# A change to a kernel

A Trainium2 kernel in raw Bass. Each change is traced through the code before it is run; then its result is given, and at the end why.

## The inputs

From the reference program:

~~~python
D_MODEL = 1024
BATCH = 1
SEQ = 256
DEPTH = 1
D_MIX = D_MODEL
C_CONV = D_MIX // 4
C_POOL = D_MIX // 4
C_ATTN = D_MIX - C_CONV - C_POOL
DIFF_HEADS = 4
DIFF_HEAD_DIM = C_ATTN // (2 * DIFF_HEADS)
CONV_WIDTH = 31
POOL_WINDOWS = (2, 4, 8, 16)
POOL_GROUP = C_POOL // len(POOL_WINDOWS)
N_IN = 2 * C_CONV + C_POOL + 3 * C_ATTN
N_EXPERT_GROUPS = 4
EXPERTS_PER_GROUP = 4
N_EXPERTS = N_EXPERT_GROUPS * EXPERTS_PER_GROUP
D_EXPERT = D_MODEL // 4
MOE_TOP_K = 2
ATTN_BLOCK = 128
NORM_EPS = 1e-6
DEPTH_2 = 2
HEAD_DIM = 64
A_Q_HEADS = 8
A_KV_HEADS = 2
WINDOW = 128
B_HEADS = 8
WIN_ROWS = 8
WIN_COLS = 16
QCOLS = 16
KCOLS = QCOLS + WIN_COLS
C_Q_HEADS = 8
C_KV_HEADS = 2
A_Q = A_Q_HEADS * HEAD_DIM
A_KV = A_KV_HEADS * HEAD_DIM
B_W = B_HEADS * HEAD_DIM
C_Q = C_Q_HEADS * HEAD_DIM
C_KV = C_KV_HEADS * HEAD_DIM
BRANCH_WIDTH = A_Q
N_BRANCH = 3
IN_SIZES = (A_Q, A_KV, A_KV, B_W, B_W, B_W, C_Q, C_KV, C_KV, N_BRANCH * D_MODEL)
D_FF = 2816
META = 16
BLOCK = 128
def setup_inputs(seed=0):
    out = dict(first_inputs(seed))
    for name, value in second_inputs(seed + 1).items():
        if name != "x":
            out[name + "_2"] = value
    return out
def setup_inputs(seed=0):
    import zlib
    import numpy as np
    out = dict(_drawn_inputs(seed))
    spreads = {}
    factors = {'conv_b': 3.695,
     'conv_ln_g': 4.726,
     'conv_ln_b': 7.047,
     'conv_pw_b': 3.74,
     'pool_scale': 3.844,
     'q_norm_g': 4.844,
     'k_norm_g': 4.341,
     'router_g_b': 8.0,
     'router_e_b': 8.0,
     'ffn1_norm_2': 6.122,
     'mix_norm_2': 8.0,
     'sink_a_2': 8.0,
     'rpb_b_2': 6.469,
     'qnorm_c_2': 8.0,
     'knorm_c_2': 8.0,
     'ffn2_norm_2': 6.295,
     'final_norm_2': 2.726}
    for name, (base, spread) in spreads.items():
        noise = np.random.default_rng([zlib.crc32(name.encode()), seed]).standard_normal(out[name].shape)
        drawn = base * np.exp(spread * noise) if base else spread * noise
        out[name] = __import__('jax').numpy.asarray(drawn.astype(out[name].dtype))
    for name, factor in factors.items():
        out[name] = (out[name] * factor).astype(out[name].dtype)
    return out
~~~

## The kernel

This version passes the check below. Parts that the changes do not touch are left out, as marked.

~~~python
from contextlib import ExitStack
import numpy as np
import concourse.bass as bass
from concourse import mybir
F32 = mybir.dt.float32
F32R = mybir.dt.float32r
I32 = mybir.dt.int32
ALU = mybir.AluOpType
ACT = mybir.ActivationFunctionType
AX = mybir.AxisListType
P = 128
D = 1024
KD = D // P
SEQ = 256
META = 16
L = SEQ + META
EPS = 1e-6
LAYERS = 2
HD = 64
FF = 2816
FT = FF // P
HEADS1 = 4
MOE_T = 4096 // P
# ... lines 24 to 29 stand in the diff
IN1, OUT1 = 18, 8
MOE_C = 2 * MOE_HALF + MOE_HALF * KD // BLK
# ... lines 32 to 34 left out
QKV_T, GATE_T = 24, 24
BRANCH_C, OUT_C = 3 * 4 * KD // BLK, KD
LAYER_C = 2 * FFN_C + QKV_T + GATE_T + BRANCH_C + OUT_C
CHUNKS = B1_CHUNKS + LAYERS * LAYER_C
# ... lines 39 to 41 left out
OUTS = B1_OUTS + LAYERS * LAYER_O
R_KA, R_KC, R_KB, R_QA, R_QC, R_QB = 0, 1, 2, 6, 10, 14
QKV_ORDER = ([("kA", 0), ("kC", 0)] + [("kB", t) for t in range(4)] + [("v", t) for t in range(6)]
# ... lines 45 to 57 stand in the diff
CASTC_IN_LAYER = 1 + QKV_EVENT_LIST.index(("castC", 0))
IN1_ORDER = ([("q", 0), ("k", 0), ("q", 1), ("k", 1), ("v", 0), ("v", 1), ("a", 0), ("g", 0), ("a", 1), ("g", 1),
              ("q", 2), ("k", 2), ("q", 3), ("k", 3), ("v", 2), ("v", 3), ("p", 0), ("p", 1)])
IN1_AT = {e: c for c, e in enumerate(IN1_ORDER)}
KEYS_A, KEYS_B = (4, 5, 0, 1), (2, 3, 6, 7)
MISC = ["stat", "sum0", "spread0", "spread1", "v0", "conv", "conv_mean", "conv_var", "sum1", "conv_spread",
        "spread2", "spread3", "v1", "pointwise"]
MISC_AT = {e: i for i, e in enumerate(MISC)}
B1_EVENTS = [("router", 0), ("gates_turn", 0)] + [("gates_cast", e) for e in range(8)]
B1E = {e: i for i, e in enumerate(B1_EVENTS)}
B1_AUX = len(B1_EVENTS)
# ... lines 69 to 73 left out
BRANCH_AT = {e: u for u, e in enumerate(BRANCH_ORDER)}
def pair_tiles(p):
    typ, t = p // 4, p % 4
    return typ, t, (R_QA, R_QB, R_QC)[typ] + t, (R_KA, R_KB + t, R_KC)[typ]
def v_column(typ, t, b):
# ... lines 79 to 85 stand in the diff
C_QN1 = C_PS + 2
C_SUB = C_QN1 + 2
C_LAM = C_SUB + 1
C_RB = C_LAM + 4
C_FIRST = C_RB + 20
# ... lines 91 to 98 stand in the diff
NM = M_MA + 3 * L
class Count:
    def __init__(self, start=0):
        self.n, self.term, self.stack = start, 0, []
    def up(self, k=1):
        self.n += k
        return k
# ... lines 106 to 116 left out
def build(nc, stream, xT, cols, mats, b1mats, rpbz, u_rows, out):
    with ExitStack() as ctx:
        def sb(name, shape, dt=F32):
            return ctx.enter_context(nc.sbuf_tensor(name, shape, dt))
        def sem(name):
            return ctx.enter_context(nc.semaphore(name))
# ... lines 123 to 130 left out
        qk = sb("qk", [P, 18, L])
        G = sb("G", [P, GATE_T, L])
# ... lines 133 to 138 left out
        col = sb("col", [P, NC])
        mat = sb("mat", [P, NM])
        small = sb("small", [P, 256])
        router_w = sb("router_w", [P, KD, 20])
        PS = ctx.enter_context(nc.psum_tensor("PS", [P, 8, 512], F32))
# ... lines 144 to 165 left out
        Sm = G[:, 21, :]
# ... lines 167 to 178 left out
        late = mat[:, M_TAB:M_TAB + 7 * L]
# ... lines 180 to 189 left out
        conv_ms, conv_rs = small[:, 184:186], small[:, 186:188]
        qk_gain = small[:, 188:190]
# ... lines 192 to 197 stand in the diff
        chunk_used = sem("chunk_used")
        out_free = sem("out_free")
        aux_out, aux_free = sem("aux_out"), sem("aux_free")
        h_landed = [sem(f"h_landed{i}") for i in range(4)]
        cols_landed, consts_landed = sem("cols_landed"), sem("consts_landed")
        warm_ready, x_squared = sem("warm_ready"), sem("x_squared")
        x_hi_done, x_lo_done = sem("x_hi_done"), sem("x_lo_done")
        squares_summed, rstd_done = sem("squares_summed"), sem("rstd_done")
# ... lines 206 to 211 stand in the diff
            sem("probs_ready"), sem("turned0_out"), sem("turned1_out"), sem("probsT_act"), sem("probsT_dve"))
        m_scores_out, m_logits_ready, m_exp_done, m_rden_ready, m_probs_ready, m_turned_out, m_probsT = (
# ... lines 214 to 222 left out
        half_summed, ones_landed = sem("half_summed"), sem("ones_landed")
# ... lines 224 to 241 left out
        dve_step, act_step, pool_step = sem("dve_step"), sem("act_step"), sem("pool_step")
# ... lines 243 to 275 left out
        def pair_hi(act, l, p):
            act.wait_ge(pv_out, l * PAIRS + p + 1)
            act.activation(a_hi[:, p, 0:SEQ], PS[:, 7, 0:SEQ], ACT.Copy).then_inc(o_hi_done, 1)
        def m_out(a, m):
            return a[:, 4 * m:4 * m + 4, SEQ:L], PS[:, 6, 0:64].rearrange("p (t i) -> p t i", t=4)
        def m_hi(act, l, m):
            act.wait_ge(m_pv_out, l * 3 + m + 1)
            to, of = m_out(a_hi, m)
            act.activation(to, of, ACT.Copy).then_inc(m_hi_done, 1)
        def sig(act, ob, l, k, nt):
            j = BRANCH_ORDER[k][1] * KD + BRANCH_ORDER[k][0]
            act.wait_ge(out_free, ob + (FFN_UP + KD + QKV_T + j + 1))
            act.activation(G[:, j, 0:nt], G[:, j, 0:nt], ACT.Sigmoid).then_inc(gate_sig, 1)
# ... lines 289 to 303 left out
        def _(sp):
            sp.dma_start(h[:, 0:2, :], xT[:, 0:2, :]).then_inc(h_landed[0], 16)
            sp.dma_start(col[:, :], cols).then_inc(cols_landed, 16)
            sp.dma_start(raw[:, 0, :], stream[0]).then_inc(raw_landed[0], 16)
            for i in range(1, 4):
# ... lines 309 to 321 stand in the diff
            sp.dma_start(Gf[:, 2048:4096], b1mats[:, 3328:5376]).then_inc(conv_w_landed, 16)
            sp.dma_start(bB[:, 0:1024], b1mats[:, 2048:3072]).then_inc(pool_consts_landed, 16)
            sp.dma_start(late[:, 1648:1904], b1mats[:, 3072:3328]).then_inc(pool_consts_landed, 16)
            for n in range(3 * RING, IN1 - 2):
                reload(n, n % RING)
            sp.wait_ge(setup_done, 1)
            sp.wait_ge(conv_input, 1)
            sp.dma_start(u_rows[0], U[:, 0, :]).then_inc(u_stored[0], 16)
            reload(IN1 - 2, (IN1 - 2) % RING)
            sp.wait_ge(conv_input, 2)
            sp.dma_start(u_rows[1], U[:, 1, :]).then_inc(u_stored[1], 16)
            for i in range(2):
                sp.wait_ge(u_stored[i], 16)
                for s in range(4):
                    src = bass.AP(u_rows.tensor, i * P * UW_T + s, [[UW_T, 32], [32 * UW_T, 4], [1, TAP_T]])
                    sp.dma_start(U4[i][32 * s:32 * s + 32, :, :], src).then_inc(taps_landed[i], 16)
# ... lines 338 to 340 left out
            sp.wait_ge(chunk_used, IN1 + OUT1 - 1)
            sp.dma_start(late, mats[:, M_TAB:]).then_inc(tables_landed, 16)
            with sp.Fori(8, STREAM // RING) as i:
# ... lines 344 to 347 left out
            for j in range(KD // 2):
                sp.wait_ge(out_ready, j + 1)
                sp.dma_start(out[:, 2 * j:2 * j + 2, :], qk[:, 2 * j:2 * j + 2, 0:SEQ]).then_inc(stored, 16)
            sp.wait_ge(stored, 16 * (KD // 2))
        @block.scalar
        def _(act):
            def split_hi(n, slot):
# ... lines 355 to 361 left out
                act.activation(w_hi[:, slot, :], raw[:, slot, :], ACT.Copy).then_inc(hi_done, 1)
            def norm_hi(v, m, o, n_tok=L):
                act.wait_ge(out_free, o + 1)
                act.activation(x_hi[:, m, 0:n_tok], h[:, m, 0:n_tok], ACT.Copy,
                               scale=col[:, bass.ds(C_G + v * KD + m, 1)]).then_inc(x_hi_done, 1)
            ff = Count()
            def ffn_up(c0, slot0, o, tiles, n_tok, one_split=False):
# ... lines 369 to 372 left out
                def turn(c, o, f, first):
                    for s in range(4):
# ... lines 375 to 380 left out
                        if s % 2 == 1 and not (first and s == 1 and one_split):
                            act.wait_ge(out_free, o + s)
# ... lines 383 to 410 left out
            def head_tile(c):
# ... lines 412 to 414 left out
                act.activation(qk[:, t, 0:SEQ], PS[:, c % 2, 0:SEQ], ACT.Copy).then_inc(qk_raw, 1)
                act.activation(head_sq[:, t % 4, :], PS[:, c % 2, 0:SEQ], ACT.Square).then_inc(in_free[c % 2], 1)
            def values_out(j):
                e = f"v{j}"
                act.wait_ge(misc_out, MISC_AT[e] + 1)
                act.activation(v1[:, :, 2 * j * P:2 * (j + 1) * P], PS[:, misc_bank(e), 0:512].rearrange("p (k c) -> p k c", k=2),
                               ACT.Copy).then_inc(misc_free[misc_bank(e) % 2], 1)
# ... lines 422 to 428 left out
            def probs1_out(hd):
                act.wait_ge(turned1_done, hd + 1)
                for m in range(2):
                    at = 6 * P * (hd % 2) + 3 * P * m
                    act.activation(PT[:, at:at + 3 * P], PS[:, pair_bank(hd, m), 0:3 * P], ACT.Copy).then_inc(probs1_copied, 1)
# ... lines 434 to 444 left out
            def conv_gates(i):
                c = IN1_AT["g", i]
                act.wait_ge(in_free[c % 2], in_bank_uses(c))
                act.activation(qk[:, 12 + i, 0:SEQ], qk[:, 12 + i, 0:SEQ], ACT.Sigmoid).then_inc(conv_gate, 1)
# ... lines 449 to 477 left out
            def h_square(m):
                act.wait_ge(out_free, m + 1)
# ... lines 480 to 540 left out
            act.activation(rstd[:, 0:SEQ], PS[:, 7, 0:SEQ], ACT.Copy).then_inc(rstd_done, 1)
# ... lines 542 to 546 left out
            act.wait_ge(out_free, OUT1 + 1)
            act.activation(S_sb[:, 0, 0, 0:SEQ], S_sb[:, 0, 0, 0:SEQ], ACT.Silu).then_inc(act_done, 1)
            act.wait_ge(aux_out, B1E["gates_turn", 0] + 1)
            act.activation(gates_T, PS[0:48, 5, 0:SEQ], ACT.Copy).then_inc(gates_hi, 1)
            split_hi(IN1 + OUT1 + 5, (IN1 + OUT1 + 5) % RING)
            def gates_out(half):
                for e in range(4 * half, 4 * half + 4):
                    k = B1E["gates_cast", e]
                    act.wait_ge(aux_out, k + 1)
                    act.activation(gates_bc[:, 2 * e:2 * e + 2, :], PS[:, 4 + k % 4, 0:512].rearrange("p (u t) -> p u t", u=2),
                                   ACT.Copy).then_inc(aux_free, 1)
# ... lines 558 to 565 left out
            def final_gain(m):
                act.wait_ge(out_free, OUTS - KD + m + 1)
                if m == KD - 1:
                    act.activation(S_sb[:, 0, 0, 0:SEQ], h[:, m, 0:SEQ], ACT.Square).then_inc(h_squared, 1)
                act.activation(qk[:, m, 0:SEQ], h[:, m, 0:SEQ], ACT.Copy,
                               scale=col[:, C_G + 8 * KD + m:C_G + 8 * KD + m + 1]).then_inc(final_gained, 1)
            for l in range(LAYERS):
                nt, units = tokens(l), meta_units(l)
                cb = l * LAYER_C + B1_CHUNKS
                ob = l * LAYER_O + B1_OUTS
                sl, bk = B2S, 0
# ... lines 577 to 588 stand in the diff
                    i = 4 * (p % 2) + 2 * b + qt
                    tile = S4[:, p % 2, b, qt, 0:L]
                    act.wait_ge(logits_ready, l * 48 + 4 * p + 2 * b + qt + 1)
                    act.activation(tile, tile, ACT.Exp, scale=-1.0, bias=minp[:, i:i + 1],
                                   accum_out=sump[:, i:i + 1]).then_inc(exp_done, nexp.up())
                def turned0(p):
                    act.wait_ge(turned0_out, l * PAIRS + p + 1)
                    act.activation(PT_b[0], PS[:, 6, 0:512], ACT.Copy).then_inc(probsT_act, 1)
                def m_exp(m):
# ... lines 598 to 603 left out
                    if m == 0:
                        act.activation(summ[:, 1:2], minm[:, 0:1], ACT.Exp,
                                       bias=col[:, bass.ds(l * 9 + (C_SINK + 8), 1)]).then_inc(m_exp_done, 1)
                def m_turned(m):
                    act.wait_ge(m_turned_out, l * 3 + m + 1)
                    if m == 1:
                        act.activation(PTm[0:META, 0:192], PS[0:META, 6, 0:192], ACT.Copy).then_inc(m_probsT, 2)
                        return
                    act.activation(PTm, PS[:, 6, 0:256], ACT.Copy).then_inc(m_probsT, 1)
                    act.activation(PTm2[0:META, :], PS[0:META, 6, 256:384], ACT.Copy).then_inc(m_probsT, 1)
# ... lines 614 to 617 left out
                def meta_queries(m):
                    if m == 2:
                        act.wait_ge(roped, l * 10 + 10)
                    act.activation(q_meta[:, m // 2, :].rearrange("p (t i) -> p t i", t=4),
                                   qk[:, (R_QA, None, R_QC)[m]:(R_QA, None, R_QC)[m] + 4, SEQ:L], ACT.Copy).then_inc(q_meta_done, 1)
                act.wait_ge(roped, l * 10 + 5)
                if units:
                    meta_queries(0)
                for s in range(PAIRS + 1):
# ... lines 627 to 643 left out
                    if s < 4:
                        for b in range(2):
                            i = 4 * (s % 2) + 2 * b
                            act.activation(snkp[:, i:i + 2], minp[:, i:i + 2], ACT.Exp,
                                           bias=col[:, bass.ds(l * 9 + (C_SINK + s + 4 * b), 1)]).then_inc(exp_done, nexp.up())
# ... lines 649 to 659 left out
                def mixed_hi(m):
                    act.wait_ge(mixed_ready, l * KD + m + 1)
                    act.activation(a_hi[:, 12 + m, 0:nt], S_sb[:, m % 2, 0, 0:nt], ACT.Copy).then_inc(mix_hi_done, 1)
# ... lines 663 to 682 left out
        def _(pe):
            ax = Count()
            def aux_begin():
                k = ax.n
                if not (isinstance(ax.now, int) and k < 4):
                    pe.wait_ge(aux_free, ax.now - 3)
                return 4 + k % 4
            def aux_end(mm):
                mm.then_inc(aux_out, ax.up())
# ... lines 692 to 703 left out
            def chunk8(n, slot, o, bk, n_tok, xh, xl, ready=None, lag=4, within=None):
                pe.wait_ge(lo_done, n + 1)
                if not isinstance(o, int) or o >= lag:
                    pe.wait_ge(out_free, o - (lag - 1))
# ... lines 708 to 715 left out
            def stat(v):
# ... lines 717 to 732 left out
            def down(cb, slot0, ob, bk0, kt, n_tok, abase, beside=None):
                blk = 0
                for m in range(KD):
                    for k in range(kt):
# ... lines 737 to 739 left out
                        if k == 0:
                            pe.wait_ge(out_free, ob + (m - 3))
# ... lines 742 to 763 left out
            def first_stat():
                pe.wait_ge(ones_landed, 16)
# ... lines 766 to 895 left out
            def beside_in(c):
                if c == 2:
                    first_stat()
                if c == 4:
                    pe.wait_ge(consts_landed, 16)
# ... lines 901 to 970 left out
            def router(k):
                pe.wait_ge(out_free, k + 1)
# ... lines 973 to 1007 left out
            def beside_first_turn(s):
# ... lines 1009 to 1014 left out
                if s == 3:
# ... lines 1016 to 1020 left out
                    pe.wait_ge(aux_free, B1E["gates_turn", 0] + 1)
# ... lines 1022 to 1030 left out
            for half in range(2):
# ... lines 1032 to 1034 left out
                     MOE_HALF, SEQ, ab, beside=None if half else (lambda m: gates_cast(1) if m == 1 else None))
                cb += MOE_C
# ... lines 1037 to 1043 stand in the diff
                ob = l * LAYER_O + B1_OUTS
                sl, bk = B2S, B2B
# ... lines 1046 to 1050 left out
                for t, (kind, i) in enumerate(QKV_ORDER):
                    chunk8(cb + (c + t), (sl + c + t) % RING, ob + (o + t), (bk + o + t) % 4, nt if kind[0] == "q" else L, x_hi, x_lo,
                           (x_lo_done, (l * 3 + 3) * KD) if t == 0 else None)
                    for what, i in QKV_EVENTS.get(t, []):
                        if what == "stat":
# ... lines 1056 to 1070 stand in the diff
                            pe.transpose(PS[:, b, P:2 * P], vs[:, P:2 * P], ident)
                            mm = pe.transpose(PS[0:META, b, 2 * P:3 * P], vs[:, 2 * P:L], ident)
                        elif what == "sumC":
                            pe.wait_ge(c_squared, l * 5 + 5)
                            for e in range(5):
                                mm = pe.matmul(PS[0:10, b, 0:L], mat[:, M_SEL16 + 17 * e:M_SEL16 + 17 * e + 10],
                                               G[:, e, :], start=(e == 0), stop=(e == 4))
                        else:
                            pe.wait_ge(c_rstd, l + 1)
                            for u in range(2):
                                mm = pe.matmul(PS[64 * u:64 * u + 64, b, 0:L],
                                               ident[0:10, 2 * i + u:2 * i + u + 1].to_broadcast([10, 64]),
                                               G[0:10, 9, :], start=True, stop=True)
                        aux_end(mm)
                c, o = c + QKV_T, o + QKV_T
                pe.wait_ge(out_free, ob + (o - 2))
                pe.wait_ge(aux_free, ax.now)
                pe.wait_ge(roped, l * 10 + 5)
                def scores_pair(p):
# ... lines 1090 to 1092 left out
                    if p == 8:
                        pe.wait_ge(roped, l * 10 + 10)
                    for qt in range(2):
                        for b in range(2):
                            pe.matmul(PS[:, 2 + 2 * b + qt, 0:L], qk[64 * b:64 * b + 64, rq, qt * P:(qt + 1) * P],
                                      qk[64 * b:64 * b + 64, rk, :], start=True, stop=True).then_inc(scores_out, 1)
# ... lines 1099 to 1201 left out
                for u, (m, n) in enumerate(BRANCH_ORDER):
# ... lines 1203 to 1209 left out
                    pe.wait_ge(out_free, ob + (o + u - 3))
# ... lines 1211 to 1243 left out
        def _(dve):
            st = Count()
            ax = Count()
            def step(ins):
                ins.then_inc(dve_step, st.up())
                dve.wait_ge(dve_step, st.now)
# ... lines 1250 to 1257 left out
            def aux_bank():
                dve.wait_ge(aux_out, ax.now + 1)
                return 4 + ax.n % 4
            def inverse_root(x, y, done, k, t0=None, t1=None):
                n, r = x.shape[1], x.shape[0]
                if t0 is None:
                    t0, t1 = G[0:r, 21, 0:n], G[0:r, 23, 0:n]
                    dve.wait_ge(aux_free, ax.now)
# ... lines 1266 to 1275 left out
            def mean_square(v):
                b = aux_bank()
                dve.tensor_scalar(ms, PS[:, b, 0:L], 1.0 / D, EPS, ALU.mult, ALU.add).then_inc(aux_free, ax.up())
                inverse_root(ms, rstd[:, :], rstd_done, 1)
                dve.wait_ge(rstd_done, v + 1)
            def residual(v, m, o, bk, coef, n_tok):
                dve.scalar_tensor_tensor(h[:, m, 0:n_tok], PS[:, bk, 0:n_tok], coef, h[:, m, 0:n_tok],
                                         ALU.mult, ALU.add).then_inc(out_free, 1)
                if v is not None:
                    dve.wait_ge(out_free, o + 1)
                    norm_lo(v, m)
            ff = Count()
            def ffn_up(cb, slot0, ob, bk0, tiles, n_tok, v=None, experts=None, one_split=False, beside=None):
                def finish(b, f, k):
                    dve.wait_ge(a_hi_done, ff.now + k)
                    dve.tensor_tensor(a_lo[:, bass.ds(f, 1), 0:n_tok], S_sb[:, b, 2:3, 0:n_tok],
                                      a_hi[:, bass.ds(f, 1), 0:n_tok].bitcast(F32), ALU.subtract).then_inc(a_lo_done, 1)
                def turn(c, o, i, first):
                    f = i * 2
                    for s in range(4):
# ... lines 1296 to 1306 left out
                        if s % 2 == 0:
                            if first and s == 0 and experts == 0:
                                dve.wait_ge(rstd_done, 2)
                            dve.tensor_tensor(S_sb[:, b, 0, 0:n_tok], ps, rstd[:, 0:n_tok], ALU.mult).then_inc(out_free, 1)
# ... lines 1311 to 1314 left out
                        up = S_sb[:, b, 1:2, 0:n_tok]
                        if experts is None:
                            dve.tensor_tensor(S_sb[:, b, 1, 0:n_tok], ps, scale, ALU.mult).then_inc(out_free, 1)
                        else:
                            dve.tensor_tensor(up, PS[:, (bk0 + s) % 4:(bk0 + s) % 4 + 1, 0:n_tok], scale, ALU.mult).then_inc(out_free, 1)
                        dve.wait_ge(out_free, o + (s + 1))
# ... lines 1321 to 1342 left out
            dve.memset(small[:, :], 0.0).then_inc(dve_step, st.up())
# ... lines 1344 to 1375 left out
                misc_read("stat", dve.tensor_scalar(eps_ms.unsqueeze(2), PS[:, b, L:L + 4].rearrange("p (u x) -> p u x", u=2)[:, :, 0:1],
                                                    EPS / D, EPS * EPS, ALU.mult, ALU.add))
# ... lines 1378 to 1382 left out
            def head_roots(j):
                e = f"sum{j}"
                b = misc(e)
                if j == 0:
                    dve.wait_ge(misc_free[misc_bank("stat") % 2], misc_uses("stat"))
# ... lines 1388 to 1407 left out
            def logits(hd):
# ... lines 1409 to 1411 left out
                for m in range(2):
                    b = pair_bank(hd, m)
                    for qt in range(2):
                        k, e = (qt + 1) * P, 2 * m + qt
                        dve.tensor_tensor_reduce(B1S(hd, m, qt, k), PS[:, b, qt * P:qt * P + k], alibi[:, hd, qt, 0:k],
                                                 -0.125, 3.0e38, ALU.add, ALU.min, b1c(hd, e)).then_inc(logits1_ready, 1)
# ... lines 1418 to 1468 left out
            def conv_mix_lo():
# ... lines 1470 to 1472 left out
                for i in range(2):
                    dve.scalar_tensor_tensor(a_lo[:, i, 0:SEQ], PS[:, b, i * SEQ:(i + 1) * SEQ], col[:, C_PWB + i:C_PWB + i + 1],
                                             a_hi[:, i, 0:SEQ].bitcast(F32), ALU.add, ALU.subtract).then_inc(conv_lo, 1)
# ... lines 1476 to 1483 left out
            def out1_tile(m):
# ... lines 1485 to 1488 left out
                dve.scalar_tensor_tensor(h[:, m, 0:SEQ], out1_acc(m), 1.0, h[:, m, 0:SEQ], ALU.mult, ALU.add).then_inc(out_free, 1)
                dve.wait_ge(out_free, m + 1)
# ... lines 1491 to 1584 left out
            dve.scalar_tensor_tensor(router_cols(20, 20), PS[:, b, 32:52], rs_t[:, 1:2], col[:, C_RB:C_RB + 20], ALU.mult, ALU.add)\
               .then_inc(aux_free, ax.up())
            split_lo(IN1 + OUT1 + 3, (IN1 + OUT1 + 3) % RING)
            dve.wait_ge(aux_free, ax.now)
# ... lines 1589 to 1598 left out
            def router_gates():
# ... lines 1600 to 1622 left out
                dve.tensor_tensor(gates_T[32:48, :], PS[32:48, b, 0:SEQ], gates_T[32:48, :].bitcast(F32), ALU.subtract)\
                   .then_inc(aux_free, ax.up())
                split_lo(IN1 + OUT1 + 5, (IN1 + OUT1 + 5) % RING)
                ax.up()
                dve.wait_ge(aux_free, ax.now)
            def gates_cast(half):
                ax.up(4 if half else 3)
                dve.wait_ge(aux_free, ax.now)
# ... lines 1631 to 1637 left out
            assert ax.n == B1_AUX
            dve.memset(biasB[:, :, :, SEQ:L], 0.0).then_inc(setup_done, 1)
            dve.wait_ge(tables_landed, 16)
            for l in range(LAYERS):
                nt, units = tokens(l), meta_units(l)
                cb = l * LAYER_C + B1_CHUNKS
                ob = l * LAYER_O + B1_OUTS
                sl, bk = B2S, B2B
# ... lines 1646 to 1652 stand in the diff
                        mean_square(l * 3 + 3)
                        step(dve.tensor_scalar(small[:, 68:77], col[:, bass.ds(l * 9 + C_SINK, 9)], -1.0, None, ALU.mult))
# ... lines 1655 to 1657 left out
                    dst = vstage[i % 2] if kind == "v" else qk[:, R_OF[kind] + i, 0:n]
                    if kind == "qB":
# ... lines 1660 to 1677 stand in the diff
                               .then_inc(aux_free, ax.up())
                        elif what == "sumC":
                            dve.tensor_scalar(G[0:10, 8, :], PS[0:10, b, 0:L], 1.0 / HD, EPS, ALU.mult, ALU.add)\
                               .then_inc(aux_free, ax.up())
# ... lines 1682 to 1688 stand in the diff
                nexp = Count()
                def logits_tile(p, b, qt):
                    i = 4 * (p % 2) + 2 * b + qt
                    if p < 4:
                        bias = mat[:, M_MA + qt * L:M_MA + (qt + 1) * L]
                        init = small[:, 68 + p + 4 * b:69 + p + 4 * b]
                    elif p < 8:
# ... lines 1696 to 1700 left out
                    dve.tensor_tensor_reduce(S4[:, p % 2, b, qt, 0:L], PS[:, 2 + 2 * b + qt, 0:L], bias,
                                             -1.0 if 4 <= p < 8 else -0.125, init, ALU.add, ALU.min,
# ... lines 1703 to 1732 left out
                def rden_pair(p):
                    i = 4 * (p % 2)
                    nexp.up(6 if p < 4 else 4)
                    dve.wait_ge(exp_done, l * 56 + nexp.n)
                    total = sump
                    if p < 4:
                        total = snkp
                        step(dve.tensor_tensor(snkp[:, i:i + 4], sump[:, i:i + 4], snkp[:, i:i + 4], ALU.add))
                    dve.reciprocal(denp[:, i:i + 4], total[:, i:i + 4]).then_inc(rden_ready, 1)
                def m_rden(m):
                    dve.wait_ge(m_exp_done, l * 4 + (2, 3, 4)[m])
                    if m == 0:
                        step(dve.tensor_tensor(summ[:, 0:1], summ[:, 0:1], summ[:, 1:2], ALU.add))
                    if m == 1:
                        step(dve.tensor_reduce(summ[0:48, :], Sm[0:48, 0:64].rearrange("p (t k) -> p t k", t=4), AX.X, ALU.add))
# ... lines 1748 to 1750 left out
                def turned1(p):
                    dve.wait_ge(turned1_out, l * PAIRS + p + 1)
                    dve.tensor_copy(PT_b[1], PS[:, 6, 0:512]).then_inc(probsT_dve, 1)
# ... lines 1754 to 1759 stand in the diff
                        m_logits(units[s - 1])
                    if s - 3 in units:
# ... lines 1762 to 1787 left out
                for s in range(BRANCH_C):
# ... lines 1789 to 1795 left out
                    for u in (2 * s, 2 * s + 1):
# ... lines 1797 to 1800 left out
                        dve.tensor_tensor(S_sb[:, m % 2, n, 0:nt], PS[:, (bk + o + u) % 4, 0:nt], G[:, n * KD + m, 0:nt],
                                          ALU.mult).then_inc(out_free, 1)
# ... lines 1803 to 1817 left out
            dve.tensor_scalar(ms_t.unsqueeze(2), PS[:, b, 0:4].rearrange("p (u x) -> p u x", u=2)[:, :, 0:1], 1.0 / D, EPS,
                              ALU.mult, ALU.add).then_inc(aux_free, ax.up())
            dve.wait_ge(aux_free, ax.now)
# ... lines 1821 to 1827 left out
        def _(pool):
            st = Count()
            def step(ins):
                ins.then_inc(pool_step, st.up())
                pool.wait_ge(pool_step, st.now)
            def sum_squares(o, n=KD):
                for m in range(n):
                    if o is not None:
                        pool.wait_ge(out_free, o + (m + 1))
# ... lines 1837 to 1865 left out
            for t in range(2):
# ... lines 1867 to 1869 left out
                for g in range(2 * t + 2):
                    nxt, r0 = (UW, UQ)[g % 2], 2 * w - 1
                    p0 = 64 if g == 2 * t + 1 else 0
                    step(pool.tensor_tensor(nxt[p0:P, t, r0:L], last[p0:P, t, r0:L], last[p0:P, t, r0 - w:L - w], ALU.add))
# ... lines 1874 to 1878 left out
            for m in range(1, KD - 1):
                pool.wait_ge(h_squared, m + 1)
                ins = pool.tensor_tensor(acc[:, 0:SEQ], squares[:, 0, :] if m == 1 else acc[:, 0:SEQ], squares[:, m, :], ALU.add)
# ... lines 1882 to 1886 left out
            pool.wait_ge(tables_landed, 16)
            for l in range(LAYERS):
# ... lines 1889 to 1900 stand in the diff
                        pool.wait_ge(m_rden_ready, l * 3 + m + 1)
                        if m == 1:
# ... lines 1903 to 1914 left out
                for m in range(KD):
                    total = S_sb[:, m % 2, 0, 0:nt]
                    for n in (1, 2):
                        pool.wait_ge(out_free, ro + (BRANCH_AT[m, n] + 1))
                        ins = pool.tensor_tensor(total, total, S_sb[:, m % 2, n, 0:nt], ALU.add)
# ... lines 1920 to 1924 left out
                sum_squares(ob + (LAYER_O - KD), KD if l < LAYERS - 1 else KD - 1)
def dense_mask(allowed):
    return np.where(allowed, 0.0, -1.0e30).astype(np.float32)
def by_query_tile(a):
# ... lines 1929 to 1931 left out
    return full.reshape(n, P, -1).transpose(1, 0, 2).reshape(P, -1)
def constants():
    c = np.zeros((P, NM), np.float32)
# ... lines 1935 to 1942 stand in the diff
    for t in range(4):
        c[:, M_SEL4 + 4 * t + t] = 1.0
    pos = np.concatenate([np.arange(SEQ) + META, np.arange(META)])
# ... lines 1946 to 1948 left out
    def table(dim, where):
        inv = np.float32(10000.0) ** (-np.arange(0, dim, 2, dtype=np.float32) / np.float32(dim))
        ang = (where.astype(np.float32)[None, :] * inv[:, None]).astype(np.float32)
        cos, sin = np.cos(ang), np.sin(ang)
# ... lines 1953 to 1959 stand in the diff
    band = dense_mask(band)
    c[:, M_MA:M_MA + 2 * L] = by_query_tile(band[:SEQ])
    c[:, M_MA + 2 * L:M_MA + 3 * L] = np.tile(band[SEQ:], (8, 1))
    return c
def neighbourhood_bias(rpb):
    tq = np.arange(SEQ)
# ... lines 1966 to 1970 left out
    full = np.full((LAYERS, 8, SEQ, SEQ), -1.0e30, np.float32)
    full[:, :, ok] = rpb[:, :, dr[ok], dc[ok]]
    return full.reshape(LAYERS, 8, 2, P, SEQ).transpose(0, 1, 3, 2, 4)
def block1_constants():
    c = np.zeros((P, 2048 + 512), np.float32)
    tq = np.arange(SEQ)
# ... lines 1977 to 1981 left out
    for g, win in enumerate((2, 4, 8, 16)):
# ... lines 1983 to 1988 left out
def kernel(**inputs):
# ... lines 1990 to 1995 left out
    def put(blocks):
        nonlocal at
        n = blocks.shape[0] // BLK
        stream[at:at + n] = blocks.reshape(n, BLK, P, P).transpose(0, 2, 1, 3)
        at += n
    def put_w(w):
        put(tiles(w).reshape(-1, P, P))
# ... lines 2003 to 2010 left out
    put(w[:, KEYS_B, :, :].reshape(-1, P, P))
    for half in range(2):
        es = range(8 * half, 8 * half + 8)
        for e in es:
            g, u = tiles(a["w_gate"][0, e]), tiles(a["w_up"][0, e])
            put(np.stack([g, u], 1).reshape(-1, P, P))
        put_w(a["w_down"][0, 8 * half:8 * half + 8].reshape(-1, D))
    def ffn(w_in, w_out):
        g, u = tiles(w_in[:, :FF]), tiles(w_in[:, FF:])
        put(np.stack([g, u], 1).reshape(-1, P, P))
        put_w(w_out)
    pairs = np.concatenate([np.r_[64 * t:64 * t + 64, 64 * (t + 4):64 * (t + 4) + 64] for t in range(4)])
    for l in range(LAYERS):
# ... lines 2024 to 2029 stand in the diff
        wb = [tiles(x) for x in wb]
        put(np.concatenate([wb[n][m] for m, n in BRANCH_ORDER]))
# ... lines 2032 to 2035 left out
    col = np.zeros((P, NC), f)
    def by_tile(v):
        return v.reshape(-1, P).T
    gains = [a["attn_norm_g"][0], a["ffn_norm_g"][0]]
    for l in range(LAYERS):
        gains += [a["ffn1_norm_2"][l], a["mix_norm_2"][l], a["ffn2_norm_2"][l]]
    gains.append(a["final_norm_2"])
# ... lines 2043 to 2050 stand in the diff
        col[:, at_:at_ + 2] = by_tile(a[name][0])
    col[:, C_QN1] = np.tile(a["q_norm_g"][0], 2)
    col[:, C_QN1 + 1] = np.tile(a["k_norm_g"][0], 2)
    col[:, C_SUB] = a["attn_sub_norm_g"][0]
    for k, name in enumerate(("lambda_q1", "lambda_k1", "lambda_q2", "lambda_k2")):
        col[:64, C_LAM + k] = a[name][0]
    col[:, C_RB:C_RB + 20] = np.concatenate([a["router_g_b"][0], a["router_e_b"][0]])[None, :]
    col[:, C_FIRST:C_FIRST + 4] = np.arange(4, 0, -1)[None, :]
    for e in range(16):
        col[[e, 32 + e], C_SEL + e] = 1.0
    rw = np.concatenate([a["router_g_w"][0], a["router_e_w"][0]], axis=1)
    col[:, C_RW:] = rw.reshape(KD, P, 20).transpose(1, 0, 2).reshape(P, -1)
    b1 = np.zeros((P, 2048 + 512 + 512 + 256 + 2048), f)
    b1[:, :2560] = block1_constants()
    b1[:, 2560:3072] = a["conv_pw_w"][0].reshape(2, P, 256).transpose(1, 0, 2).reshape(P, -1)
# ... lines 2066 to 2069 left out
    taps[:CONVW] = a["conv_w"][0].reshape(CONVW, 2, 4, 32)
    taps = taps.reshape(TAPS, 4, 2, 4, 32).transpose(1, 4, 2, 3, 0)
    cw = np.zeros((4, 32, 2, 4, TAPS, 32), f)
    ch = np.arange(32)
    cw[:, ch, :, :, :, ch] = taps.transpose(1, 0, 2, 3, 4)
    b1[:, 3328:5376] = cw.reshape(P, -1)
# ... lines 2076 to 2089 left out
~~~

## The check

Each version is built for the chip and then run in the instruction-level simulator with its race detector on. The run must end, and the outputs must be finite and agree with the reference within bounds. A version can fail by a data race, a semaphore race, a deadlock, NaN or inf, wrong values, a read of memory that it has not written, or a refusal by the build. The simulator fills memory that was never written with NaN and refuses most reads of bytes that still belong to an earlier tile. The race detector takes semaphore waits and drains, with what follows from them, as order. Queue order serves between TensorE's matmuls and transposes, except in the row-tile case below; on another engine it does not order a compute instruction's write after an earlier compute instruction's read, whatever the distance. It also counts as data races, when nothing orders them, two engines on one PSUM bank and 32-partition quadrant, reads included; two matmuls from different row tiles of one tiling mode into one bank and quadrant; and two Pool instructions in which different Q7 cores both read or both write the same 16 partitions, the cores being counted from each operand's start partition. A wait on an engine's compute instruction covers its earlier compute instructions. Most reads of SBUF or PSUM bytes last written under another tensor's name are refused, padding included.

## Change 1, to the kernel above

~~~diff
--- before.py
+++ after.py
@@ -24,6 +24,8 @@
 MOE_HALF = MOE_T // 2
 CONVW = 31
 LAM_INIT = 0.2
+AXIAL = np.r_[0:16, 32:48, 16:32, 48:64]
+ACROSS = (np.arange(HD) + HD // 2) % HD
 BLK = 8
 RING = 4
 AHEAD = 3
@@ -45,13 +47,16 @@
              + [("qC", t) for t in range(4)] + [("qA", t) for t in range(4)] + [("qB", t) for t in range(4)])
 R_OF = {"kA": R_KA, "kC": R_KC, "kB": R_KB, "qA": R_QA, "qC": R_QC, "qB": R_QB}
 C_TILES = [R_KC] + [R_QC + t for t in range(4)]
-QKV_EVENTS = {0: [("stat", 0)], 4: [("swapA", R_KA)], 16: [("sumC", 0)]}
+ROPE_TILES = [R_KA] + [R_QA + t for t in range(4)] + C_TILES
+ROPES = len(ROPE_TILES)
+SCALED_AT = {0: 0, 1: 1, 2: 2, 3: 3, 5: 4, 6: 5, 7: 6, 8: 7, 9: 8, 4: 9}
+SWAP_ORDER = [0, 5, 6, 7, 8, 9, 1, 2, 3, 4]
+SWAP_AT = {2: 0, 3: 5, 13: 6, 14: 7, 15: 8, 16: 9, 17: 1, 18: 2, 19: 3, 20: 4}
+ROPE_AT = {4: [0], 18: [1], 19: [2], 20: [3], 21: [4]}
+QKV_EVENTS = {0: [("stat", 0)], 16: [("sumC", 0)]}
 for _t in range(6):
     QKV_EVENTS[7 + _t] = [("v", _t)]
-for _t in range(4):
-    QKV_EVENTS[17 + _t] = [("swapA", R_QA + _t)]
-QKV_EVENTS[20] += [("castC", i) for i in range(5)]
-QKV_EVENTS[22] = [("swapC", r) for r in C_TILES]
+QKV_EVENTS[20] = [("castC", i) for i in range(5)]
 QKV_EVENT_LIST = [e for t in range(QKV_T) for e in QKV_EVENTS.get(t, [])]
 AUX_QKV = len(QKV_EVENT_LIST)
 LAYER_A = 2 + AUX_QKV
@@ -79,7 +84,7 @@
     return (2 + t if typ == 1 else (0 if typ == 0 else 1)) * P + 64 * b
 C_G = 0
 C_QN = C_G + 9 * KD
-C_SINK = C_QN + 2 * LAYERS
+C_SINK = C_QN + 4 * LAYERS
 C_CONVB = C_SINK + 9 * LAYERS
 C_LNG, C_LNB, C_PWB = C_CONVB + 2, C_CONVB + 4, C_CONVB + 6
 C_PS = C_PWB + 2
@@ -91,8 +96,8 @@
 C_SEL = C_FIRST + 4
 C_RW = C_SEL + 16
 NC = C_RW + KD * 20
-M_ID, M_ONES, M_PA, M_PC = 0, P, 2 * P, 3 * P
-M_SEL16 = 4 * P
+M_ID, M_ONES = 0, P
+M_SEL16 = 2 * P
 M_SEL4 = M_SEL16 + 9 * 17
 M_TAB = M_SEL4 + 16
 M_MA = M_TAB + 4 * L
@@ -192,6 +197,8 @@
         squares = qk[:, 0:KD, 0:SEQ]
         def router_cols(at, n):
             return S_f[:, 1664 + at:1664 + at + n]
+        def swap_tile(k):
+            return G[:, 10 + k, :]
         gates_bc = Gf[:, 0:16 * SEQ].rearrange("p (e t) -> p e t", e=16)
         raw_landed = [sem(f"raw_landed{s}") for s in range(RING)]
         hi_done, lo_done = sem("hi_done"), sem("lo_done")
@@ -206,6 +213,7 @@
         act_done, a_ready = sem("act_done"), sem("a_ready")
         a_hi_done, a_lo_done = sem("a_hi_done"), sem("a_lo_done")
         c_squared, c_rstd, roped = sem("c_squared"), sem("c_rstd"), sem("roped")
+        swapped, swap_scaled = sem("swapped"), sem("swap_scaled")
         scores_out, logits_ready, exp_done, rden_ready = (
             sem("scores_out"), sem("logits_ready"), sem("exp_done"), sem("rden_ready"))
         probs_ready, turned0_out, turned1_out, probsT_act, probsT_dve = (
@@ -309,13 +317,13 @@
                 sp.dma_start(h[:, 2 * i:2 * i + 2, :], xT[:, 2 * i:2 * i + 2, :]).then_inc(h_landed[i], 16)
             for s in range(1, RING):
                 sp.dma_start(raw[:, s, :], stream[s]).then_inc(raw_landed[s], 16)
-            sp.dma_start(mat[:, 0:M_PA], mats[:, 0:M_PA]).then_inc(ones_landed, 16)
+            sp.dma_start(mat[:, 0:M_SEL16], mats[:, 0:M_SEL16]).then_inc(ones_landed, 16)
             def reload(n, slot):
                 sp.wait_ge(lo_done, n - (RING - 1))
                 sp.dma_start(raw[:, slot, :], stream[n]).then_inc(raw_landed[slot], 16)
             for n in range(RING, 2 * RING):
                 reload(n, n % RING)
-            sp.dma_start(mat[:, M_PA:M_TAB], mats[:, M_PA:M_TAB]).then_inc(consts_landed, 16)
+            sp.dma_start(mat[:, M_SEL16:M_TAB], mats[:, M_SEL16:M_TAB]).then_inc(consts_landed, 16)
             sp.dma_start(alibi, b1mats[:, 0:2048].rearrange("p (h t k) -> p h t k", h=4, t=2)).then_inc(alibi_landed, 16)
             for n in range(2 * RING, 3 * RING):
                 reload(n, n % RING)
@@ -577,12 +585,19 @@
                 ffn_up(cb, sl, ob, FT, L)
                 down(cb + FFN_UP, (sl + FFN_UP) % RING, ob + FFN_UP, FT, l * 3 + 3)
                 c, o = FFN_C, FFN_UP + KD
+                def swap(k):
+                    act.wait_ge(out_free, ob + (o + (0, 16, 17, 18, 19, 1, 12, 13, 14, 15)[k] + 1))
+                    for g in range(4):
+                        act.activation(swap_tile(k)[32 * g:32 * g + 32, :], qk[32 * (g ^ 1):32 * (g ^ 1) + 32, ROPE_TILES[k], :],
+                                       ACT.Copy).then_inc(swapped, 1)
                 for t, (kind, i) in enumerate(QKV_ORDER):
                     split_hi(cb + (c + t + AHEAD), (sl + c + t + AHEAD) % RING)
                     if kind in ("kC", "qC"):
                         e = 0 if kind == "kC" else 1 + i
                         act.wait_ge(out_free, ob + (o + t + 1))
                         act.activation(G[:, e, :], qk[:, R_OF[kind] + i, :], ACT.Square).then_inc(c_squared, 1)
+                    if t in SWAP_AT:
+                        swap(SWAP_AT[t])
                 c, o = c + QKV_T, o + QKV_T
                 nexp = Count()
                 def exp_tile(p, b, qt):
@@ -1037,7 +1052,6 @@
                 ob += 2 * MOE_HALF + KD
                 ab += MOE_HALF
             assert ax.n == B1_AUX, (ax.n, B1_AUX)
-            castC_at = B1_AUX + CASTC_IN_LAYER
             for l in range(LAYERS):
                 nt, units = tokens(l), meta_units(l)
                 cb = l * LAYER_C + B1_CHUNKS
@@ -1056,15 +1070,7 @@
                             stat(l * 3 + 3)
                             continue
                         b = aux_begin()
-                        if what in ("swapA", "swapC"):
-                            if what == "swapA":
-                                tt = 0 if i == R_KA else 16 + i - R_QA
-                                pe.wait_ge(out_free, ob + (o + tt + 1))
-                            else:
-                                pe.wait_ge(aux_free, l * LAYER_A + (castC_at + C_TILES.index(i) + 1))
-                            perm = mat[:, M_PA:M_PA + P] if what == "swapA" else mat[:, M_PC:M_PC + P]
-                            mm = pe.matmul(PS[:, b, 0:L], perm, qk[:, i, :], start=True, stop=True)
-                        elif what == "v":
+                        if what == "v":
                             pe.wait_ge(out_free, ob + (o + 6 + i + 1))
                             vs = vstage[i % 2]
                             pe.transpose(PS[:, b, 0:P], vs[:, 0:P], ident)
@@ -1646,7 +1652,11 @@
                 ffn_up(cb, sl, ob, bk, FT, L, l * 3 + 2)
                 down(cb + FFN_UP, (sl + FFN_UP) % RING, ob + FFN_UP, (bk + FFN_UP) % 4, FT, 0.5, l * 3 + 3, L)
                 c, o = FFN_C, FFN_UP + KD
-                swaps = 0
+                def swap_there(k):
+                    dve.wait_ge(swapped, l * 4 * ROPES + 4 * (SWAP_ORDER.index(k) + 1))
+                def rope(k):
+                    swap_there(k)
+                    dve.tensor_tensor(swap_tile(k), swap_tile(k), mat[:, M_TAB + L:M_TAB + 2 * L], ALU.mult).then_inc(swap_scaled, 1)
                 for t, (kind, i) in enumerate(QKV_ORDER):
                     split_lo(cb + (c + t + AHEAD), (sl + c + t + AHEAD) % RING)
                     if t == 0:
@@ -1660,18 +1670,13 @@
                         dve.scalar_tensor_tensor(dst, ps, 0.125, rstd[:, 0:n], ALU.mult, ALU.mult).then_inc(out_free, 1)
                     else:
                         dve.tensor_tensor(dst, ps, rstd[:, 0:n], ALU.mult).then_inc(out_free, 1)
+                    for k in ROPE_AT.get(t, []):
+                        rope(k)
                     for what, i in QKV_EVENTS.get(t, []):
                         if what == "stat":
                             continue
                         b = aux_bank()
-                        if what in ("swapA", "swapC"):
-                            tab = M_TAB + (0 if what == "swapA" else 2 * L)
-                            if swaps >= 3:
-                                dve.wait_ge(roped, l * 10 + swaps - 2)
-                            dve.tensor_tensor(G[:, 17 + swaps % 3, :], PS[:, b, 0:L], mat[:, tab + L:tab + 2 * L], ALU.mult)\
-                               .then_inc(aux_free, ax.up())
-                            swaps += 1
-                        elif what == "v":
+                        if what == "v":
                             step(dve.tensor_copy(v_tok[:, 0:2, i * P:(i + 1) * P],
                                                  PS[:, b, 0:2 * P].rearrange("p (k c) -> p k c", k=2)))
                             dve.tensor_copy(v_tok[0:META, 2, i * P:(i + 1) * P], PS[0:META, b, 2 * P:3 * P])\
@@ -1682,7 +1687,10 @@
                             inverse_root(G[0:10, 8, :], G[0:10, 9, :], c_rstd, 1)
                         else:
                             r = C_TILES[i]
-                            gn = bass.ds(l * 2 + C_QN + (1 if i == 0 else 0), 1)
+                            gn, gs = (bass.ds(l * 4 + C_QN + x + (1 if i == 0 else 0), 1) for x in (0, 2))
+                            swap_there(5 + i)
+                            dve.scalar_tensor_tensor(swap_tile(5 + i), swap_tile(5 + i), col[:, gs], PS[:, b, 0:L],
+                                                     ALU.mult, ALU.mult).then_inc(swap_scaled, 1)
                             dve.scalar_tensor_tensor(qk[:, r, :], qk[:, r, :], col[:, gn], PS[:, b, 0:L],
                                                      ALU.mult, ALU.mult).then_inc(aux_free, ax.up())
                 c, o = c + QKV_T, o + QKV_T
@@ -1754,6 +1762,8 @@
                     dve.tensor_copy(PT2[0:META, :], PS[0:META, 7, 0:2 * SEQ]).then_inc(probsT_dve, 1)
                 def gate_out(j):
                     dve.wait_ge(chunk_used, cb + (c + j + 1))
+                    if j == 10:
+                        dve.wait_ge(roped, l * ROPES + ROPES)
                     dve.tensor_tensor(G[:, j, 0:nt], PS[:, j % 2, 0:nt], rstd[:, 0:nt], ALU.mult).then_inc(out_free, 1)
                 for s in range(PAIRS + 1):
                     if s - 1 in units:
@@ -1889,12 +1899,14 @@
                 nt, units = tokens(l), meta_units(l)
                 ob = l * LAYER_O + B1_OUTS
                 sum_squares(ob + FFN_UP)
-                SWAPS = [(k, e) for k, e in enumerate(QKV_EVENT_LIST) if e[0] in ("swapA", "swapC")]
-                for n, (k, (what, i)) in enumerate(SWAPS):
-                    tab = M_TAB + (0 if what == "swapA" else 2 * L)
-                    pool.wait_ge(aux_free, l * LAYER_A + (B1_AUX + 1 + k + 1))
+                for k, i in enumerate(ROPE_TILES):
+                    tab = M_TAB + (0 if k < 5 else 2 * L)
+                    pool.wait_ge(swap_scaled, l * ROPES + SCALED_AT[k] + 1)
+                    if k >= 5:
+                        pool.wait_ge(aux_free, l * LAYER_A + (B1_AUX + CASTC_IN_LAYER + k - 5 + 1))
+                        step(pool.tensor_tensor(swap_tile(k), swap_tile(k), mat[:, tab + L:tab + 2 * L], ALU.mult))
                     step(pool.tensor_tensor(qk[:, i, :], qk[:, i, :], mat[:, tab:tab + L], ALU.mult))
-                    pool.tensor_tensor(qk[:, i, :], qk[:, i, :], G[:, 17 + n % 3, :], ALU.add).then_inc(roped, 1)
+                    pool.tensor_tensor(qk[:, i, :], qk[:, i, :], swap_tile(k), ALU.add).then_inc(roped, 1)
                 for s in range(PAIRS):
                     if s - 1 in units:
                         m = units[s - 1]
@@ -1935,8 +1947,6 @@
     c[:, M_ID:M_ID + P] = np.eye(P)
     c[:, M_ONES:M_ONES + P] = 1.0
     p = np.arange(P)
-    c[(p + 32) % 64 + p // 64 * 64, M_PA + p] = 1.0
-    c[(p + 16) % 32 + p // 32 * 32, M_PC + p] = 1.0
     for t in range(8):
         c[p, M_SEL16 + 17 * t + 2 * t + p // 64] = 1.0
     c[:, M_SEL16 + 17 * 8 + 16] = HD / 256
@@ -1953,7 +1963,7 @@
         return np.concatenate([cos, cos]), np.concatenate([-sin, sin])
     cosA, sinA = table(64, pos)
     (cr, sr), (cc, sc) = table(32, row), table(32, column)
-    for k, a in enumerate((cosA, sinA, np.concatenate([cr, cc]), np.concatenate([sr, sc]))):
+    for k, a in enumerate((cosA, sinA, np.concatenate([cr, cc])[AXIAL], np.concatenate([sr, sc])[AXIAL])):
         c[:, M_TAB + k * L:M_TAB + (k + 1) * L] = np.concatenate([a, a])
     real = t >= 0
     band = (np.abs(pos[:, None] - pos[None, :]) <= 128) | ~real[None, :]
@@ -2024,6 +2034,7 @@
         ffn(a["ffn1_w_in_2"][l], a["ffn1_w_out_2"][l])
         w = a["w_in_2"][l]
         qa, ka, va, qb, kb, vb, qc, kc, vc, gates = np.split(w, np.cumsum([512, 128, 128, 512, 512, 512, 512, 128, 128]), axis=1)
+        kc, qc = (x.reshape(D, -1, HD)[:, :, AXIAL].reshape(D, -1) for x in (kc, qc))
         for part in (ka, kc, kb, va, vc, vb, qc[:, pairs], qa[:, pairs], qb, gates):
             put_w(part)
         wb = [a["w_branch_2"][l, 0][pairs], a["w_branch_2"][l, 1], a["w_branch_2"][l, 2][pairs]]
@@ -2043,8 +2054,10 @@
     for v, g in enumerate(gains):
         col[:, C_G + v * KD:C_G + (v + 1) * KD] = by_tile(g)
     for l in range(LAYERS):
-        col[:, C_QN + 2 * l] = np.tile(a["qnorm_c_2"][l], 2)
-        col[:, C_QN + 2 * l + 1] = np.tile(a["knorm_c_2"][l], 2)
+        for k, name in enumerate(("qnorm_c_2", "knorm_c_2")):
+            g = a[name][l][AXIAL]
+            col[:, C_QN + 4 * l + k] = np.tile(g, 2)
+            col[:, C_QN + 4 * l + 2 + k] = np.tile(g[ACROSS], 2)
         col[:, C_SINK + 9 * l:C_SINK + 9 * l + 8] = a["sink_a_2"][l][None, :]
         col[:, C_SINK + 9 * l + 8] = np.repeat(a["sink_a_2"][l], META)
     for at_, name in ((C_CONVB, "conv_b"), (C_LNG, "conv_ln_g"), (C_LNB, "conv_ln_b"), (C_PWB, "conv_pw_b"), (C_PS, "pool_scale")):
~~~

### Trace

1. Hunks in order.
- AXIAL and ACROSS: index arrays for head dims.
- ROPE_TILES (ten tiles), SCALED_AT, SWAP_ORDER, SWAP_AT, ROPE_AT; the swapA and swapC events go, so AUX_QKV and LAYER_A shrink.
- C_QN gets 4 columns per layer. M_PA and M_PC go, M_SEL16 becomes 2*P.
- `swap_tile(k)` is G row 10+k, rows 10 to 19. New semaphores `swapped`, `swap_scaled`.
- SP: bounds of two constant DMAs.
- ACT: `swap(k)`, four 32-partition copies from qk into G.
- PE: swap matmuls and their waits go.
- DVE: `rope(k)`, an extra multiply in castC, and a `roped` wait at gate 10.
- Pool: a new rope loop.
- Host: tables, weights and gains permuted.

2. Tile numbering. ROPE_TILES = [0, 6,7,8,9, 1, 10,11,12,13], that is kA, qA0-3, kC, qC0-3. QKV_ORDER puts kA at t=0, kC at 1, kB at 2-5, v at 6-11, qC at 12-15, qA at 16-19, qB at 20-23. The tuple `(0, 16, 17, 18, 19, 1, 12, 13, 14, 15)[k]` names exactly those t. So each copy waits for its own tile's out_free.

3. Does `swap_there` count correctly? SWAP_AT runs k=0 at t2, 5 at t3, 6,7,8,9 at t13-16, and 1,2,3,4 at t17-20, which is SWAP_ORDER. Each swap adds 4. In layer 0, rope(0) waits for 4; castC waits for 8,12,16,20,24; rope(1) to rope(4) wait for 28,32,36,40. Layer 1 adds 40. The values match.

4. Does `swap_scaled` count correctly? DVE increments at t4 (k0), t18 (k1), t19 (k2), t20 (k3, before the events), castC five times (k5-9), then t21 (k4). Positions 0,1,2,3,then 4..8,then 9 equal SCALED_AT. Pool at k=4 waits for 10, and by then k5-9 are scaled too.

5. Could these waits form a cycle? DVE at t20 in rope(3) needs ACT's swap(3), issued at t19 and waiting on tile 18's out_free, already given. ACT's splits before it reach chunk 22, while DVE has already split 23. At t21, rope(4) needs swap(4) at ACT's t20, waiting on tile 19. At t4, rope(0) needs ACT's t2. Pool needs only DVE. PE's castC needs aux_free from DVE's castC, which waits on swaps done by ACT's t16. The printed lines leave no cycle.

6. Aux counters. Events are now stat, six v, sumC, five castC: 13, so LAYER_A is 15. The index of castC 0 is 8, so CASTC_IN_LAYER is 9. With B1_AUX = 10, the layer 0 castC 0 is aux number 19 (zero-based), freed at 20. Pool waits for `B1_AUX + CASTC_IN_LAYER + 0 + 1` = 20, and for 24 at k=9. Layer 1 gives 35. PE and DVE walk the same event list, so banks 4+n%4 agree: 7,4,5,6,7. The fifth castC takes bank 7 after aux_free reaches 20, via `ax.now - 3`.

7. Bank reads in castC. Both DVE reads of PS[b] come after `aux_bank()`, and only the second increments aux_free. A wait on it covers the earlier one. No PE write can meet the first read.

8. qk hazards. Can the in-place castC write, or Pool's multiply, overtake ACT's read? castC calls `swap_there(5 + i)` before its qk write. For k<5 Pool waits on swap_scaled, which DVE increments after its own `swapped` wait. DVE's read of its earlier qk write is covered through ACT's out_free wait and back through `swapped`. The Trainium skill's Vector engine page says pipeline flushing does not make same-engine reads safe; the semaphore path does here.

9. Pool. For k>=5 it waits for both swap_scaled and aux_free, then `step` on the swap-tile multiply, `step` on the qk multiply, then the add. Every operand covers 128 partitions from partition 0, so each core reads what it wrote, with waits as well. The order of increments stays five A tiles, then five C tiles, so `roped, l * 10 + 5` and `+ 10` keep their meaning.

10. G rows. Within QKV the printed users are rows 0-4 (squares), 8, 9, and 21, 23 (inverse_root); rows 10-19 are clear of these. gates_bc occupied rows up to 15, but those reads precede layer 0's out_free values. Gates overwrite row j: j<10 stays below the swap tiles, and `if j == 10` waits for `roped` = l*10+10. Layer 1's copies wait for out_free after layer 0's gate reads. The placement of vstage is in lines left out, so that overlap cannot be tested.

11. Removed PE waits. Scores on kA and qA wait for roped +5, C pairs for +10. aux_free after QKV now covers DVE only to t20 instead of t22. Could p=0 scores, writing banks 2-5, meet the reads of t22 or t23? `out_free, ob + (o - 2)` covers through t21. The old waits reached t22 but not t23, whose bank is (B2B+3)%4 because FFN_UP+KD is 52. If the visible even counts carry through, B2B is even; since the before version passes, t23 cannot have been in bank 3, which leaves B2B = 2 and t22, t23 in banks 0 and 1. B2B's own line is left out.

12. Meta columns. In a layer where nt is SEQ, ACT reads columns SEQ:L of q tiles. Layer 0's full width, where meta units run, wrote them, and the removed matmul read the same span. Nothing unwritten is shown.

13. Operands. ACT copies 32 partitions at starts 0, 32, 64, 96 between SBUF tensors, with partitions stepped only through dim 0. DVE's rope has both SBUF inputs at partition 0. castC takes its only PSUM tensor as in1, with a [P,1] scalar. All are legal.

14. Arithmetic. For A, row p<32 takes x[p+32] times -sin, as table(64) intends. For C, AXIAL order is r-first, c-first, r-second, c-second; a 32 swap pairs original 0-15 with 16-31 and 32-47 with 48-63, as the old 16-swap did. The table becomes -sinr,-sinc,sinr,sinc. The swapped raw value needs the source's gain, `g[ACROSS]`, at +2. For i=0, gn is column 1 and gs column 3, the k gains. Kc and qc weights are permuted alike per head before `pairs`; v is not, so dot products are unchanged and the sum of squares is invariant.

15. Constants. The DMAs 0:M_SEL16 and M_SEL16:M_TAB tile the prefix. `late` still spans 1904 columns. mat shrinks by 1024 bytes per partition and col grows by 16, so space is no issue. DVE reads the sine table after `tables_landed`.

16. Weighing. No fault appears in the printed lines. The riskiest new access is DVE's gate write over swap tiles that Pool may still read, closed by `dve.wait_ge(roped, l * ROPES + ROPES)`. The open risks are vstage's place and B2B. The forecast is a pass.

Verdict before the run: it passes the check (chance of passing: 86 in 100).

### Result

The version passed the check. It also gave the right result on a Trainium2 chip.

## Why change 1 passed

A near version failed with a data race:

~~~text
RaceCondition: Single-core race (core 0)
WRITE(G) without proper synchronization with prior op READ(G) which is Pool instruction #68, but this WRITE is only synchronized with Pool instructions through #60.
Prior Instruction I-15911 :  PL TensorTensor wait:S[pool_step]>=50 out=[dt.float32@qk_set+2176:[[4896, 128], [1, 272]]] in=[dt.float32@qk_set+2176:[[4896, 128], [1, 272]], dt.float32@G_set+3536:[[6528, 128], [1, 272]]] op=AluOpType.add  update:S[roped]++1
[cut]
~~~

From that version to this one:

~~~diff
--- before.py
+++ after.py
@@ -1671,4 +1671,6 @@
                     else:
                         dve.tensor_tensor(dst, ps, rstd[:, 0:n], ALU.mult).then_inc(out_free, 1)
+                    for k in ROPE_AT.get(t, []):
+                        rope(k)
                     for what, i in QKV_EVENTS.get(t, []):
                         if what == "stat":
@@ -1692,6 +1694,4 @@
                             dve.scalar_tensor_tensor(qk[:, r, :], qk[:, r, :], col[:, gn], PS[:, b, 0:L],
                                                      ALU.mult, ALU.mult).then_inc(aux_free, ax.up())
-                    for k in ROPE_AT.get(t, []):
-                        rope(k)
                 c, o = c + QKV_T, o + QKV_T
                 nexp = Count()
~~~

Pool takes the tiles in ROPE_TILES order but learns that DVE has scaled an A tile only from the shared count `swap_scaled`, so SCALED_AT must match DVE's issue order. The tight spot is t = 20, where `rope(3)` and five castC events all increment it. `for k in ROPE_AT.get(t, []):` stands before the event loop, so DVE's order is k = 0, 1, 2, 3, 5 to 9, 4. For k = 3 Pool waits for l * 10 + 4, which only `rope(3)` supplies.

The near version ran the events first. castC 0 then made the fourth increment and `rope(3)` the ninth. Pool could start k = 3 before DVE had scaled that swap tile.

The message fits: qk offset 2176 / 272 is row 8, ROPE_TILES[3], and G offset 3536 / 272 is row 13, `swap_tile(3)`. The reader is Pool's final add for k = 3. The unnamed writer is likely DVE's in-place multiply in `rope(3)`, which nothing orders with that add.

The deciding rule comes from the code: a count identifies a tile only if increments arrive in the order the table assumes. The gate writes from row 10 on are a separate hazard, closed by `dve.wait_ge(roped, l * ROPES + ROPES)`.

The trace in hindsight. The forecast was right. Step 4 decided it: it placed k3 "before the events" at t20 and matched the order to SCALED_AT, the very order the near version breaks. Step 16 ranks the gate write as riskiest, though the near version broke at step 4's place. Step 10 left the place of vstage open, and step 11 inferred B2B from unseen counts; step 12 leaned on unprinted uses of the meta columns. The simulator pass shows no race there in that check, and the chip run gave the right result, but neither prints the missing lines or proves the value 2 for B2B.

To carry over. When one semaphore counts completions of several tiles and a table maps each tile to a count, list the producer's increments in issue order, above all where two loops increment it in the same trip, and compare them with the table.
